# A change to a kernel

A Trainium2 kernel in Tile. Each change is traced through the code before it is run; then its result is given, and at the end why.

## The inputs

From the reference program:

~~~python
D_MODEL = 1024
BATCH = 1
SEQ = 1024
DEPTH = 1
CHUNK = 64
Q_BLOCK = 128
MIX_WIDTH = D_MODEL
GLA_WIDTH = MIX_WIDTH // 2
DSA_WIDTH = MIX_WIDTH - GLA_WIDTH
GLA_HEADS = 4
GLA_DV = GLA_WIDTH // GLA_HEADS
GLA_DK = GLA_DV // 2
GLA_QK = GLA_HEADS * GLA_DK
GLA_LOWRANK = 16
GLA_TAU = 16.0
DSA_HEADS = 8
DSA_DH = DSA_WIDTH // DSA_HEADS
IDX_HEADS = 8
IDX_DIM = 64
TOPK_MAX = 256
D_FF = 2816
LN_EPS = 1e-5
RMS_EPS = 1e-6
DEEPNORM_ALPHA = (2.0 * DEPTH) ** 0.25
DEEPNORM_BETA = (8.0 * DEPTH) ** -0.25
IN_SPLITS = (GLA_QK, GLA_QK, GLA_WIDTH, GLA_WIDTH, GLA_LOWRANK,
             DSA_WIDTH, DSA_WIDTH, DSA_WIDTH, IDX_HEADS * IDX_DIM, IDX_DIM, IDX_HEADS)
IN_TOTAL = 2 * GLA_QK + 2 * GLA_WIDTH + GLA_LOWRANK + 3 * DSA_WIDTH + IDX_HEADS * IDX_DIM + IDX_DIM + IDX_HEADS
kernel_name = "hymba_gla_dsa_macaron_deepnorm"
_drawn_inputs = setup_inputs
def setup_inputs(seed: int = 0) -> dict:
    key = jax.random.key(seed)
    ks = jax.random.split(key, 17)
    nrm = lambda k, shape, fan_in, gain=1.0: jax.random.normal(k, shape, jnp.float32) * (gain * fan_in ** -0.5)
    return {
        "x": jax.random.normal(ks[0], (BATCH, SEQ, D_MODEL), jnp.float32),
        "w_in": nrm(ks[1], (DEPTH, D_MODEL, IN_TOTAL), D_MODEL),
        "w_gla_a2": nrm(ks[2], (DEPTH, GLA_LOWRANK, GLA_QK), GLA_LOWRANK),
        "b_gla_a": 0.1 * jax.random.normal(ks[3], (DEPTH, GLA_QK), jnp.float32),
        "gla_norm_g": 1.0 + 0.02 * jax.random.normal(ks[4], (DEPTH, GLA_DV), jnp.float32),
        "w_out": nrm(ks[5], (DEPTH, MIX_WIDTH, D_MODEL), MIX_WIDTH, DEEPNORM_BETA),
        "ffn1_w_gu": nrm(ks[6], (DEPTH, D_MODEL, 2 * D_FF), D_MODEL),
        "ffn1_w_down": nrm(ks[7], (DEPTH, D_FF, D_MODEL), D_FF, DEEPNORM_BETA),
        "ffn2_w_gu": nrm(ks[8], (DEPTH, D_MODEL, 2 * D_FF), D_MODEL),
        "ffn2_w_down": nrm(ks[9], (DEPTH, D_FF, D_MODEL), D_FF, DEEPNORM_BETA),
        "ln1_g": 1.0 + 0.02 * jax.random.normal(ks[10], (DEPTH, D_MODEL), jnp.float32),
        "ln1_b": 0.02 * jax.random.normal(ks[11], (DEPTH, D_MODEL), jnp.float32),
        "ln2_g": 1.0 + 0.02 * jax.random.normal(ks[12], (DEPTH, D_MODEL), jnp.float32),
        "ln2_b": 0.02 * jax.random.normal(ks[13], (DEPTH, D_MODEL), jnp.float32),
        "ln3_g": 1.0 + 0.02 * jax.random.normal(ks[14], (DEPTH, D_MODEL), jnp.float32),
        "ln3_b": 0.02 * jax.random.normal(ks[15], (DEPTH, D_MODEL), jnp.float32),
    }
def setup_inputs(seed=0):
    import zlib
    import numpy as np
    out = dict(_drawn_inputs(seed))
    spreads = {}
    factors = {'b_gla_a': 6.666,
     'gla_norm_g': 24.136,
     'ln2_g': 2.863,
     'ln2_b': 2.716,
     'ln3_g': 8.246,
     'ln3_b': 8.229}
    for name, (base, spread) in spreads.items():
        noise = np.random.default_rng([zlib.crc32(name.encode()), seed]).standard_normal(out[name].shape)
        drawn = base * np.exp(spread * noise) if base else spread * noise
        out[name] = __import__('jax').numpy.asarray(drawn.astype(out[name].dtype))
    for name, factor in factors.items():
        out[name] = (out[name] * factor).astype(out[name].dtype)
    return out
~~~

## The kernel

This version passes the check below. Parts that the changes do not touch are left out, as marked.

~~~python
from contextlib import ExitStack, contextmanager
import concourse.bass as bass
import concourse.tile as tile
from concourse import mybir
from concourse.masks import make_identity
F32 = mybir.dt.float32
F32R = mybir.dt.float32r
BF16 = mybir.dt.bfloat16
F16 = mybir.dt.float16
I32 = mybir.dt.int32
U8 = mybir.dt.uint8
AF = mybir.ActivationFunctionType
# ... lines 13 to 15 left out
P = 128
T = 1024
D = 1024
KD = D // P
FF = 2816
NF = FF // P
NB = T // P
# ... lines 23 to 54 left out
        raw = self.raw(f"raw{i}")
# ... lines 56 to 72 left out
        return pool.tile([P, 1024], F32, tag="raw", name=name, bufs=2)
# ... lines 74 to 81 left out
def v_cols(t):
    return t.rearrange("p (k f) -> p k f", k=KD)
# ... lines 84 to 89 left out
class Block:
    def __init__(self, ctx, tc, aps):
# ... lines 92 to 100 left out
        self.wpool = E(tc.tile_pool(name="wpool", bufs=1))
        self.ps_pj = E(tc.tile_pool(name="ps_pj", bufs=2, space=PSUM))
# ... lines 103 to 110 left out
        self.fill = []
# ... lines 112 to 114 left out
    def in_order(self, *engines):
        body = self.nc.cur_bb.bb.instructions
        last = body[-1]
        yield
        body = self.nc.cur_bb.bb.instructions
        start = next(k for k in reversed(range(len(body))) if body[k] is last) + 1
# ... lines 121 to 132 left out
    def any_order(self):
        last = self.nc.cur_bb.bb.instructions[-1]
        yield
        body = self.nc.cur_bb.bb.instructions
        start = next(k for k in reversed(range(len(body))) if body[k] is last) + 1
        self.loose.update(i.name for i in body[start:])
    def uid(self, s):
        self._ntile += 1
        return f"{s}_{self._ntile}"
    def new_half(self, slot, names=("xh", "xl"), shape=(P, KD, HT), dt=F32R):
# ... lines 143 to 145 left out
    def new_xT(self, slots=(0, 1)):
        halves = [self.new_half(i) for i in slots]
        return [[h[j] for h in halves] for j in range(2)]
    def split_T(self, src, b, xT, k0=0, k1=KD):
# ... lines 150 to 195 left out
    def two_sums(self, hl, first, second):
        for i, name in enumerate((first, second)):
            self.sums[name] = [t[:, 4 * i : 4 * i + 4, :] for t in hl]
    def turn_in(self, src, j, name):
        pt = self.ps_tp.tile([P, 4, P], F32, tag="tp", name=self.uid("tp"))
# ... lines 201 to 203 left out
    def feed(self, b, t):
        names = ("12", "22") if b >= NB // 2 else ("11", "21")
        for i, name in enumerate(names):
# ... lines 207 to 214 left out
    def plain_weights(self, r):
        out = {}
        for k, t in enumerate(r, 1):
# ... lines 218 to 222 left out
    def quad_weights(self, r, out):
        G = self.nc.gpsimd
        a11, a21, a12, a22 = [t[:, :, f * P : (f + 1) * P] for t in r for f in range(2)]
        for srcs in ((("A11", a11), ("A12", a12)), (("A22", a22),)):
            hl = [t.rearrange("p (s k f) -> p s k f", s=2, k=4) for t in self.w.pair(self.uid("q"))]
            for i, (name, src) in enumerate(srcs):
# ... lines 229 to 234 left out
        yield
        for names, t in ((("S4", "S1"), r[1]), (("S2", "S3"), r[0])):
            hl = [q.rearrange("p (k f) -> p k f", k=4) for q in self.w.pair(self.uid("q"))]
            for i, name in enumerate(names):
                out[name] = [q[:, :, i * P : (i + 1) * P] for q in hl]
            self.w.split(hl, t)
    def product(self, bank, left, right, start=True, stop=True):
# ... lines 242 to 244 left out
        for k in range(4):
# ... lines 246 to 249 left out
            while self.fill and self.fill[0][0] <= self.step:
                self.fill.pop(0)[1]()
# ... lines 252 to 255 left out
    def c_tile(self, cp, name):
        i = self.made_c % sum(n for _, n in cp)
# ... lines 258 to 260 left out
    def quad(self, a, weights, ps, cp):
# ... lines 262 to 267 left out
        def tile(name):
            return self.c_tile(cp, name)
# ... lines 270 to 273 left out
        yield
        for _ in weights:
            pass
# ... lines 277 to 287 left out
        yield c11, c12, c21, c22
    def gate_up(self, w_gu, first, fills, ps, cp, h_dram, w_down, t_dram):
        nc = self.nc
        V = nc.vector
        def fill(items):
            assert not self.fill
            self.step = 0
            self.fill = list(items)
        def quad(g, i):
            a = {}
            w = self.quad_weights(self.quad_raw(w_gu, i * FF + 2 * g * P), a)
            next(w)
            return self.quad(a, w, ps, cp)
        def store(g, h, spare):
# ... lines 302 to 308 left out
            for m, (name, _) in enumerate(self.DOWN):
# ... lines 310 to 312 left out
        fill(fills[0])
        h = {}
        for c in "12":
            for i, a in enumerate(first):
                banks = [self.bank(ps) for _ in range(2)]
# ... lines 318 to 326 left out
        fill(fills[1])
        begun = quad(1, 0)
        next(begun)
        assert not self.fill
        yield
        store(0, [h[f, c] for f in range(2) for c in "12"], [self.c_tile(cp, "s") for _ in range(3)])
# ... lines 333 to 360 left out
    def down(self, w_down, h_dram, t_dram, ps, load, after_block, after_all=None, ordered=None):
# ... lines 362 to 384 left out
        def add(bank, r, m, i):
# ... lines 386 to 388 left out
            for n, (left, right) in enumerate(((lh, wh), (lh, wl), (ll, wh))):
# ... lines 390 to 394 left out
        def stat(b, c):
            if b not in stats:
                stats[b] = self.small.tile([P, 2, 6], F32, tag="stats", name=self.uid("st"), bufs=NB)
# ... lines 398 to 441 left out
        for m, (name, _) in enumerate(self.DOWN):
            pools = ((self.ps_tp, "tp"), (self.ps_pj, "pj")) if m % 2 else ((ps, "z"), (ps, "y"))
            out = [pool.tile([P, 512], F32, tag=t, name=self.uid("pd"), bufs=2) for pool, t in pools for _ in range(2)]
# ... lines 445 to 467 left out
    def mixer_units(self, w_in, w_out):
# ... lines 469 to 481 left out
        def gla_units(p):
            u["gq", p] = add(v_cols, [(whole, cols(C_GQ + p * P))])
            u["gk", p] = add(v_cols, [(whole, cols(C_GK + p * P))])
# ... lines 485 to 527 left out
    def proj_feat(self, u, i, xT, m=P):
        return list(self.proj_steps(u, i, xT, m))[-1]
    def proj_steps(self, u, i, xT, m=P):
        nc = self.nc
        xh, xl = xT[0][i], xT[1][i]
        wh, wl = self.w.get(u)
        pt = self.ps_pj.tile([P, 512], F32, tag="pj", name=self.uid("pf"))
        for k in range(KD):
            nc.tensor.matmul(pt[:m], wh[:, k, :m], xh[:, k, :], start=(k == 0), stop=False)
            nc.tensor.matmul(pt[:m], wh[:, k, :m], xl[:, k, :], start=False, stop=False)
            nc.tensor.matmul(pt[:m], wl[:, k, :m], xh[:, k, :], start=False, stop=(k == KD - 1))
            yield pt
    def proj_tok(self, u, b, xT):
        return list(self.tok_steps(u, b, xT))[-1]
    def tok_steps(self, u, b, xT):
        nc = self.nc
        cols = slice((b % 4) * P, (b % 4) * P + P)
        xh, xl = xT[0][b // 4], xT[1][b // 4]
        pt = self.ps_pj.tile([P, 512], F32, tag="pj", name=self.uid("pt"))
        for k in range(KD):
            wh, wl = self.w.get(u + k // 2)
            nc.tensor.matmul(pt, xh[:, k, cols], wh[:, k % 2, :], start=(k == 0), stop=False)
            nc.tensor.matmul(pt, xh[:, k, cols], wl[:, k % 2, :], start=False, stop=False)
            nc.tensor.matmul(pt, xl[:, k, cols], wh[:, k % 2, :], start=False, stop=(k == KD - 1))
            yield pt
    def index_parts(self, u, xT, ip, mT, between, later):
# ... lines 554 to 558 left out
        for i in range(2):
# ... lines 560 to 569 left out
            next(between, None)
            for t in range(4):
# ... lines 572 to 578 left out
                next(between, None)
            for _ in between:
                pass
            if i == 0:
                yield
                between = later.pop()((ik_hi, ik_lo, iq))
        yield ik_hi, ik_lo, iq
# ... lines 586 to 594 left out
    def index_scores(self, b, parts, wI, ip, sp, ps, scores):
# ... lines 596 to 600 left out
        for c0 in range(0, n, w):
            for h in range(8):
# ... lines 603 to 614 left out
                if h == 3:
                    yield
            yield
        nc.gpsimd.memset(sc[0:64, n - 64 : n], NEG)
    def search_keys(self, scores, keep, sp, tp):
# ... lines 620 to 627 left out
        for gi, grp in enumerate(((2, 3, 4, 5), (6,), (7,))):
            s = {"blocks": grp, "act": gi >= 1, "id": gi, "n": (grp[-1] + 1) * P}
            t = keep.tile([P, 3, len(grp)], I32, name=f"search{gi}")
            s.update((k, t[:, j, :]) for j, k in enumerate(("ge", "thr", "cnt")))
            state.append(s)
        def count(s, value):
            count = s["cnt"].bitcast(F32)
            for j, b in enumerate(s["blocks"]):
# ... lines 636 to 662 left out
        for s in state:
            for j, b in enumerate(s["blocks"]):
# ... lines 665 to 674 left out
        above = self.small.tile([P, 1], F32, tag="mx", name=self.uid("above"))
# ... lines 676 to 724 left out
    def gla_pair(self, p, g, gp, go, sgp, ps, masks, consts, o_dram):
# ... lines 726 to 729 left out
        az = [gp.tile([P, HT], F32, tag="ee", name=self.uid("az"), bufs=2) for _ in range(2)]
# ... lines 731 to 757 left out
        yield
        gq, gk, gv, gg = g[p]
        states = [None]
        ebl = gp.tile([P, NB], F32, tag="ebl", name=self.uid("ebl"), bufs=2)
        nc.scalar.activation(ebl, bT.rearrange("p (b t) -> p b t", t=P)[:, :, P - 1], AF.Exp, scale=1.0 / 16)
        def turned_keys(i):
# ... lines 764 to 772 left out
            nc.gpsimd.tensor_mul(ke, gk[:, ts], el)
# ... lines 774 to 780 left out
        def states_of(i, kt):
            last = NB - 1 - 4 * i
            pkv = self.ps_tp.tile([P, 4, P], F32, tag="tp", name=self.uid("pkv"))
            for j in range(min(4, last)):
                for h in range(2):
                    rows = slice(h * 64, h * 64 + 64)
                    nc.tensor.matmul(
                        pkv[rows, j, :], kt[:, j, rows], gv[:, 4 * i + j, h * P : (h + 1) * P], start=True, stop=True
# ... lines 789 to 798 left out
        for i in range(2):
            ts = slice(i * HT, (i + 1) * HT)
            if not p:
                kt = turned_keys(i)
                yield
                states_of(i, kt)
                yield
            at = go.tile([P, 4, 2, P], F32, tag="at", name=self.uid("at"), bufs=1)
            for step, L in enumerate((0, 64, 32, 16, 8, 4, 2, 1)):
                if p and L == 4:
                    kt = turned_keys(i)
                if L == 8:
                    eb = gp.tile([P, HT], F32, tag="ee", name=self.uid("eb"), bufs=2)
                    nc.scalar.activation(eb, bT[:, ts], AF.Exp, scale=1.0 / 16)
                    V.tensor_mul(qe[0][:HP], gq[:HP, ts], eb[:HP])
                    nc.gpsimd.tensor_mul(qe[1][HP:], gq[HP:, ts], eb[HP:])
                if L == 0:
                    qk = kz[1]
                    nc.gpsimd.tensor_mul(qk, gk[:, ts], gq[:, ts])
# ... lines 818 to 827 left out
                    yield
# ... lines 829 to 837 left out
                kv, qv, ev, zv = [
                    t.rearrange("p (n s l) -> p n s l", s=2, l=L) for t in (gk[:, ts], gq[:, ts], ee, kk)
# ... lines 840 to 865 left out
                yield
            if p == 1 and i == 1:
                po = [self.ps_pj.tile([P, 4, P], F32, tag="pj", name=self.uid("po")) for _ in range(2)]
            else:
                po = [t.tile([P, 4, P], F32, tag="ps", name=self.uid("po")) for t in ps]
            for j in range(4):
                b = 4 * i + j
                tk = slice(j * P, (j + 1) * P)
                for h in range(2):
                    vcols = slice(h * P, (h + 1) * P)
                    nc.tensor.matmul(po[h][:, j, :], at[:, j, h, :], gv[:, b, vcols], start=True, stop=(b == 0))
# ... lines 877 to 879 left out
                if j % 2:
                    yield
            for h in range(2):
                ss = go.tile([P, 4], F32, tag="ss", name=self.uid("ss"), bufs=2)
                og = sgp.tile([P, 4, P], F32, tag=f"og{h}", name=self.uid("og"))
                sq = go.tile([P, P], BF16, tag="sq", name=self.uid("sq"), bufs=1)
# ... lines 886 to 888 left out
                rs = go.tile([P, 4], F32, tag="grs", name=self.uid("grs"), bufs=2)
                self.rsqrt(rs, ss, 4)
                for j in range(4):
                    V.scalar_tensor_tensor(
# ... lines 893 to 895 left out
                        gg[:, 4 * i + j, h * P : (h + 1) * P],
# ... lines 897 to 903 left out
                yield
# ... lines 905 to 916 left out
    def attend(self, kst, vt, bias, q_dram, qp, ep, tp, rp, ps, begin, end):
# ... lines 918 to 920 left out
        def logits(x):
            if x >= 8 * NB:
# ... lines 923 to 932 left out
            pl = ps.tile([P, 2, 512], F32, tag="lg", name=self.uid("lg"), bufs=2)
# ... lines 934 to 972 left out
                out[b] = self.ps_pj.tile([P, 4, P], F32, tag="pj", name=self.uid("pv"))
# ... lines 974 to 996 left out
        with self.in_order():
            for x in range(3):
                logits(x)
            for p in range(4 * NB):
                b, q = divmod(p, 4)
                if q == 0:
                    cat = begin(b)
                    if b + 1 < NB and b + 1 not in self.q_tiles:
# ... lines 1005 to 1014 left out
    def run(self):
# ... lines 1016 to 1022 left out
        q_dram, k_dram = [
            [[self.dram.tile([512, HT], F32, name=f"{t}_{s}{i}") for s in ("hi", "lo")] for i in range(2)]
# ... lines 1025 to 1027 left out
        with tc.tile_pool(name="masks", bufs=1, reuse_waits="tile") as mkp:
# ... lines 1029 to 1036 left out
        firsts, seconds = range(NB // 2), range(NB // 2, NB)
        def front(n, first, blocks, held, left, ps, early, fed):
# ... lines 1039 to 1041 left out
            def turned(j, name):
                src = {"T1": (j, 0), "T3": (j + 4, 0), "T2": (j + 4, 1), "T4": (j, 1)}
                src.update({"21": (j, 1), "12": (j + 4, 0), "22": (j + 4, 1)})
                def item():
# ... lines 1046 to 1050 left out
                    if (j, name) == (0, "T1"):
                        held.pop().close()
                        pool = left.enter_context(tc.tile_pool(name=f"t1_{n}", bufs=1, reuse_waits="tile"))
                        self.sums["T1"] = [pool.tile([P, 4, HT], F32R, name=f"t1{p}_{n}") for p in ("h", "l")]
# ... lines 1055 to 1059 left out
            def spread(at, gap, items):
                return [(at + int(gap * i), turned(*item)) for i, item in enumerate(items)]
# ... lines 1062 to 1076 left out
            next(work)
            return work
        def back(n, ps, src, norm, after_block, *more):
            kept, st = ExitStack(), ExitStack()
            pools = {
                t: x.enter_context(tc.tile_pool(name=f"{t}{n}", bufs=1, side="right", reuse_waits="tile"))
# ... lines 1083 to 1085 left out
            def load():
                acc = [pools["acc_a" if b < 4 else "acc_b"].tile([P, D], F32, name=f"acc{n}_{b}") for b in range(NB)]
                for b in range(NB):
                    nc.sync.dma_start(acc[b], src[b * P : (b + 1) * P, :])
                ln.extend(self.bcast_row(pools["ln"], a[f"{norm}_{t}"], f"{t}_bc") for t in ("g", "b"))
                return acc, [pools["u"].tile([P, HT], F32, name=f"u{n}_{r}") for r in range(4)]
# ... lines 1092 to 1096 left out
        def two_pools(name):
            held, tiles = [], {}
            for which, bs in (("first", firsts), ("second", seconds)):
                held.append(ExitStack())
                pool = held[-1].enter_context(tc.tile_pool(name=f"{name}_{which}", bufs=1, side="right", reuse_waits="tile"))
                tiles.update((b, pool.tile([P, D], F32, name=f"{name}{b}")) for b in bs)
            return held, tiles
        def half_pair(pool, name):
            return [pool.tile([P, KD, HT], F32R, name=f"{name}{p}") for p in ("h", "l")]
# ... lines 1106 to 1114 left out
        with ExitStack() as st:
            xp = st.enter_context(tc.tile_pool(name="sums1", bufs=1, reuse_waits="tile"))
            for names in (("11", "21"), ("22", "12"), ("T2", "T3")):
                self.two_sums(half_pair(xp, f"b{names[0]}_"), *names)
# ... lines 1119 to 1134 left out
            for _ in work:
                pass
        xp_stack = ExitStack()
        self.xpool = xp_stack.enter_context(tc.tile_pool(name="xpool", bufs=1, reuse_waits="tile"))
        x1T = self.new_xT()
# ... lines 1140 to 1143 left out
        rest, kept = back(1, ps_ff, x[0], "ln1", norm1, lambda b, k, acc: self.split_T(acc[b], b, x1T, k, k + 4), ordered)
        ff_stack.close()
        cat_stack = ExitStack()
        with ExitStack() as s2:
# ... lines 1148 to 1151 left out
            nc.gpsimd.memset(one, 1.0)
            for b in range(TOPK // P):
                nc.gpsimd.memset(bias[b], 0.0)
                nc.gpsimd.memset(bias[b][0:64, b * P + 64 : (b + 1) * P], DROP)
            with ExitStack() as s3:
                mp = s3.enter_context(tc.tile_pool(name="mix", bufs=1, reuse_waits="tile"))
                ps = [
                    s3.enter_context(tc.tile_pool(name=f"ps_mix{i}", bufs=2, space=PSUM, reuse_waits="tile"))
                    for i in range(2)
                ]
                mT = mp.tile([P, T], F32, name="mT")
                wa2 = mp.tile([P, 256], F32, name="wa2")
                nc.sync.dma_start(wa2[R_GA : R_GA + 16, :], a["w_gla_a2"][0])
                ba = mp.tile([P, 2], F32, name="ba")
                nc.sync.dma_start(ba, a["b_gla_a"][0].rearrange("(t p) -> p t", p=P))
                gn = mp.tile([P, P], F32, name="gn")
                nc.sync.dma_start(gn, a["gla_norm_g"].to_broadcast([P, P]))
                ones = mp.tile([P, 1], F32, name="onesf")
                nc.gpsimd.memset(ones, 1.0)
                s4 = ExitStack()
                ip = [s4.enter_context(tc.tile_pool(name="idx0", bufs=1, reuse_waits="tile"))]
                rest, acc = rest
                def turned():
                    for b in range(4, NB):
                        rest[b - 4]()
                        if b > 4:
                            self.split_T(acc[b - 1], b - 1, x1T)
                        yield
                    self.split_T(acc[b], b, x1T)
                scores, later = {}, []
                parts = self.index_parts(um, x1T, ip, mT, turned(), later)
                next(parts)
                kept.close()
                raw_stack.close()
                ip += [s4.enter_context(tc.tile_pool(name=f"idx{i}", bufs=1, reuse_waits="tile")) for i in (1, 2)]
                wI = ip[2].tile([P, NB, 8], F32, name="wI")
                def early(parts):
                    self.index_weights(mT, wI, 0)
                    for b in range(TOPK // P, 4):
                        yield from self.index_scores(b, parts, wI, ip[2], sp, ps, scores)
                later.append(early)
                parts = next(parts)
                ordered.close()
                gqk = s3.enter_context(tc.tile_pool(name="gqk", bufs=1, side="right", reuse_waits="tile"))
                sgp = s3.enter_context(tc.tile_pool(name="stage", bufs=2, side="right", reuse_waits="tile"))
                def stage_split(pt, dst, t, i):
                    part = [sgp.tile([P, 512], F32R, tag=f"og{j}", name=self.uid("part")) for j in range(2)]
                    nc.scalar.activation(part[0], pt, AF.Copy)
                    nc.vector.tensor_sub(part[1], pt, part[0])
                    for j in range(2):
                        nc.sync.dma_start(dst[i][j][t * P : (t + 1) * P, :], part[j].bitcast(F32))
                def dk_items():
                    for t, u in enumerate(um["dk"]):
                        self.w.need(u, u)
                        for i in range(2):
                            stage_split(self.proj_feat(u, i, x1T), k_dram, t, i)
                            yield
                tkp = s3.enter_context(tc.tile_pool(name="search", bufs=1, side="right", reuse_waits="tile"))
                with s4:
                    self.index_weights(mT, wI, 1)
                    side = dk_items()
                    for b in range(4, NB):
                        for _ in range(2):
                            next(side)
                        for _ in self.index_scores(b, parts, wI, ip[2], sp, ps, scores):
                            pass
                tp = s3.enter_context(tc.tile_pool(name="topk", bufs=1, reuse_waits="tile"))
                gp = s3.enter_context(tc.tile_pool(name="gla", bufs=1, reuse_waits="tile"))
                go = s3.enter_context(tc.tile_pool(name="gla_out", bufs=1, reuse_waits="tile"))
                qz = [gp.tile([P, HT // 2], F32, name=f"qz{j}") for j in range(2)]
                kz = [gp.tile([P, HT], F32, name=f"kz{j}") for j in range(2)]
                heads = gp.tile([P, 2], F32, name="heads")
                nc.gpsimd.memset(heads, 0.0)
                for h in range(2):
                    nc.gpsimd.memset(heads[h * 64 : h * 64 + 64, h : h + 1], 1.0)
                qe = [go.tile([P, HT], F32, name=f"qe{h}") for h in range(2)]
                for h in range(2):
                    nc.gpsimd.memset(qe[h][(1 - h) * HP : (2 - h) * HP], 0.0)
                consts = (mT, wa2, ba, ones, heads, kz, qz, qe)
                g_in = {}
                def gla_items(p):
                    gq = gqk.tile([P, T], F32, tag="gq", name=f"gq{p}", bufs=1)
                    gk = gqk.tile([P, T], F32, tag="gk", name=f"gk{p}", bufs=1)
                    for dst, u, sc in ((gq, um["gq", p], 0.125), (gk, um["gk", p], 1.0)):
                        self.w.need(u, u)
                        for i in range(2):
                            pt = self.proj_feat(u, i, x1T)
                            nc.scalar.activation(dst[:, i * HT : (i + 1) * HT], pt, AF.Copy, scale=sc)
                            yield
                    gv = go.tile([P, NB, 256], F32, tag="gv", name=f"gv{p}", bufs=1)
                    gg = go.tile([P, NB, 256], F32, tag="gg", name=f"gg{p}", bufs=1)
                    g_in[p] = (gq, gk, gv, gg)
                    u = um["gvg", p]
                    self.w.need(u, u + 3)
                    for b in range(NB):
                        for pt in self.tok_steps(u, b, x1T):
                            yield
                        nc.scalar.activation(gv[:, b, :], pt[:, 0:256], AF.Copy)
                        nc.scalar.activation(gg[:, b, :], pt[:, 256:512], AF.Copy)
                    nc.scalar.activation(gg, gg, AF.Silu)
                    for b in range(0, NB, 2):
                        gv2 = gg[:, b : b + 2, :].rearrange("p b (h f) -> p (b h) f", h=2)
                        (nc.vector if p else nc.gpsimd).tensor_mul(gv2, gv2, gn.unsqueeze(1).to_broadcast([P, 4, P]))
                def dv_items():
                    u = um["dv"]
                    self.w.need(u, u + 3)
                    for b in range(NB):
                        st = sgp.tile([P, 512], F32, tag="og0", name=self.uid("stage"))
                        nc.scalar.activation(st, self.proj_tok(u, b, x1T), AF.Copy)
                        nc.sync.dma_start(dv_dram[b // 4][b % 4 * P : (b % 4 + 1) * P, :], st)
                        yield
                def dq_steps():
                    for i in range(2):
                        for t, u in enumerate(um["dq"]):
                            for pt in self.proj_steps(u, i, x1T):
                                yield
                            stage_split(pt, q_dram, t, i)
                def gla(p):
                    return self.gla_pair(p, g_in, gp, go, sgp, ps, masks, consts, og_dram)
                for _ in gla_items(0):
                    pass
                self.interleave(dv_items(), gla(0), 3)
                items = gla_items(1)
                for _ in range(4):
                    next(items)
                side = gla(1)
                next(side)
                def fill():
                    yield from items
                    self.w.need(um["dq"][0], um["dq"][3])
                    yield from dq_steps()
# ... lines 1283 to 1296 stand in the diff
                        b, scores[b], found[b], one, lambda: tp.tile([P, T], F32, tag="work", name=self.uid("keep"), bufs=1)
                    )
            vp0 = cat_stack.enter_context(tc.tile_pool(name="att_v0", bufs=1, side="right", reuse_waits="tile"))
            catp = cat_stack.enter_context(tc.tile_pool(name="cat", bufs=4, side="right", reuse_waits="tile"))
            q0, e0, e1, tp, q1, e2, vp, rp = [
                s2.enter_context(tc.tile_pool(name=n, bufs=1, reuse_waits="tile"))
                for n in ("att_q0", "att_e0", "att_e1", "att_t", "att_q1", "att_e2", "att_v1", "att_r")
            ]
            kst = self.new_half(0, shape=(P, 4, T))
            ep = (e0, e1, e2)
            qp = []
            for i, pool in enumerate((q0, q1)):
                qq = pool.tile([P, 8, P], F32R, name=f"qq{i}")
                ql = pool.tile([P, 2, 4, P], F32R, name=f"ql{i}")
                for e in range(2):
                    nc.gpsimd.memset(ql[64 - e * 64 : 128 - e * 64, e, :, :].bitcast(F32), 0.0)
                qp.append((qq, ql))
                self.load_q(i, q_dram, qp[i])
            vt = [p.tile([P, 4, 512], F32, name=f"vt{i}") for i, p in enumerate((vp0, vp))]
            def load_keys(i):
                cs = slice(i * HT, (i + 1) * HT)
                for e in range(2):
                    for j in range(2):
                        r0 = 64 * (e ^ j)
                        src = k_dram[i][j].rearrange("(q e d) t -> e d q t", e=2, d=64)
                        nc.sync.dma_start(kst[e][r0 : r0 + 64, :, cs].bitcast(F32), src[e])
                nc.sync.dma_start(vt[i], dv_dram[i].rearrange("(b t) f -> t b f", t=P))
            load_keys(0)
            c0 = self.new_half(1)
            cat = []
            with tc.tile_pool(name="ps_att", bufs=1, space=PSUM, reuse_waits="tile") as ps:
                def begin(b):
                    c = catp.tile([P, D], F32, tag="cat", name=self.uid("cat"))
                    cat.append(c)
                    nc.sync.dma_start(c[:, 0:512], og_dram[b * P : (b + 1) * P, :])
                    if b == 1:
                        load_keys(1)
                    return c
                def end(b, c):
                    if b < 4:
                        self.split_cat(c, b, [[c0[0]], [c0[1]]])
                    if 0 < b < 5:
                        if b == 1:
                            self.w.need(um["out"][0], um["out"][0] + 3)
                        half = x1_dram[(b - 1) * P : b * P, 0:512]
                        xh = scores[NB - 1][:, 512:]
                        nc.sync.dma_start(xh, half)
                        pt = self.proj_tok(um["out"][0], b - 1, [[c0[0]], [c0[1]]])
                        nc.vector.scalar_tensor_tensor(xh, xh, ALPHA, pt, ALU.mult, ALU.add)
                        nc.sync.dma_start(half, xh)
                self.attend(kst, vt, bias, q_dram, qp, ep, tp, rp, ps, begin, end)
        with ExitStack() as st, ExitStack() as ff_stack:
            xp = st.enter_context(tc.tile_pool(name="sums2", bufs=1, reuse_waits="tile"))
            ln_stack = ExitStack()
            lp = ln_stack.enter_context(tc.tile_pool(name="ln2", bufs=1, reuse_waits="tile"))
            g_bc = self.bcast_row(lp, a["ln2_g"], "g_bc")
            b_bc = self.bcast_row(lp, a["ln2_b"], "b_bc")
            c1 = self.new_half(0)
            catT = [[c0[j], c1[j]] for j in range(2)]
            u = um["out"][0]
            self.w.need(u, u + 3)
            for b in range(4, NB):
                self.split_cat(cat[b], b, catT)
                half = x1_dram[b * P : (b + 1) * P, 0:512]
                xh = lp.tile([P, 512], F32, tag="xh", name=self.uid("x1h"), bufs=2)
                nc.sync.dma_start(xh, half)
                pt = self.proj_tok(u, b, catT)
                nc.vector.scalar_tensor_tensor(xh, xh, ALPHA, pt, ALU.mult, ALU.add)
                nc.sync.dma_start(half, xh)
            cat_stack.close()
            raw_stack = more_raw(2)
            held, acc = two_pools("x2_")
            for b in range(NB):
                nc.sync.dma_start(acc[b], x1_dram[b * P : (b + 1) * P, :])
            u = um["out"][1]
            self.w.need(u, u + 3)
            raw = [self.quad_raw(a["ffn2_w_gu"][0], c) for c in (0, FF)]
            first = [self.plain_weights(raw[0])]
            self.two_sums(half_pair(xp, "b2_"), "11", "21")
            self.turn = 0
# ... lines 1377 to 1379 left out
            for b in range(NB):
# ... lines 1381 to 1393 left out
            for _ in work:
                pass
# ... lines 1396 to 1404 left out
    def interleave(self, main, side, n, rest=True):
        for _ in main:
            for _ in range(n):
                next(side, None)
        if rest:
            for _ in side:
                pass
# ... lines 1412 to 1449 left out
~~~

## The check

Each version is built for the chip and then run in the instruction-level simulator with its race detector on. The run must end, and the outputs must be finite and agree with the reference within bounds. A version can fail by a data race, a semaphore race, a deadlock, NaN or inf, wrong values, a read of memory that it has not written, or a refusal by the build. The simulator fills memory that was never written with NaN and refuses most reads of bytes that still belong to an earlier tile. Tile gives a tile its slot at its first write; tiles of one tag take their slots in the order in which the code first writes them, while other ready work may be reordered; a deadlock over slots is found when the kernel is built. The race detector takes semaphore waits and drains, with what follows from them, as order. Queue order serves between TensorE's matmuls and transposes, except in the row-tile case below; on another engine it does not order a compute instruction's write after an earlier compute instruction's read, whatever the distance. It also counts as data races, when nothing orders them, two engines on one PSUM bank and 32-partition quadrant, reads included; two matmuls from different row tiles of one tiling mode into one bank and quadrant; and two Pool instructions in which different Q7 cores both read or both write the same 16 partitions, the cores being counted from each operand's start partition. A wait on an engine's compute instruction covers its earlier compute instructions. Most reads of SBUF or PSUM bytes last written under another tensor's name are refused, padding included.

## Change 1, to the kernel above

~~~diff
--- before.py
+++ after.py
@@ -1283,14 +1283,14 @@
                 fill = fill()
                 with self.in_order():
                     next(fill)
-                    for n in (7,) * 8 + (8, 0, 0, 0) + (6,) * 8:
+                    for n in (7,) * 8 + (8, 0, 0, 0) + (7,) * 7 + (9,):
                         next(side)
                         for _ in range(n):
                             next(fill)
-                    for _ in fill:
-                        pass
                     for _ in side:
                         pass
+                for _ in fill:
+                    pass
                 found = self.search_keys(scores, bp, tkp, tp)
                 for b in scores:
                     bias[b] = self.keep_keys(
~~~

### Trace

1. The diff has one hunk with two edits.
 - The third part of the count tuple goes from `(6,) * 8` to `(7,) * 7 + (9,)`. The number of trips stays 20. The edit changes how `fill` (the rest of `gla_items(1)`, then `dq_steps`) interleaves with `side = gla(1)`. It touches PSUM tag "pj" in `ps_pj` (bufs=2), tags og0/og1 in `sgp` (bufs=2), weight units and `q_dram`.
 - `for _ in fill: pass` moves from before the drain of `side` to after it, and outside `self.in_order()`.

2. Yields in `fill`. `gla_items(1)` yields 2×2 = 4 times for gq/gk, and `for _ in range(4): next(items)` consumes those. Then NB × KD = 64 yields follow from `tok_steps`. `dq_steps` yields 2 × len(um["dq"]) × 8. The line `self.w.need(um["dq"][0], um["dq"][3])` and the 512 rows of `q_dram` in 128-row pieces give 4 units, so 64 yields. The total is 128.

3. Calls to `next(fill)`.
 - Before: 1 + 56 + 8 + 48 = 113, and the drain took the remaining 15 yields and the tail.
 - After: 1 + 56 + 8 + 49 + 9 = 123.
 - Does `next(fill)` raise StopIteration? 123 ≤ 128, so it does not. `next(side)` is called 20 times in both versions.

4. Position at the end of the loop. Calls 1 to 64 are the gv/gg projections. Call 65, the last of trip 9, finishes the Silu and `gn` multiply and emits k=0 of the first dq projection; this part is unchanged.
 - Call 65+m is dq yield m+1.
 - After trip 13: call 72, yield 8, the last k of projection (i=0, t=0). Its `stage_split` is not yet emitted.
 - After trip 16: call 93, yield 29, projection 3 at k=4.
 - After trip 19: call 114, yield 50.
 - After trip 20: call 123, yield 59 = 7×8 + 3. Projection 7 (i=1, t=3) has k=0,1,2 emitted.
 - Its tile `pt = self.ps_pj.tile([P, 512], F32, tag="pj", name=self.uid("pf"))` is written and holds one of two "pj" slots. Its release needs k=3..7 and `stage_split`, which now stand in the moved drain.

5. What is left in `side`? Per half, the L loop has 8 steps with one `yield` each, in the `L == 0` step the conditional one (the lines around it are left out). Then come 2 yields in the `j` loop and 2 in the `h` loop.
 - Half i=0 therefore has at least 12 yields. The 8 + 1 + 3 = 12 trips fit this, with three zero counts around the output stage.
 - The last 8 trips fit the L steps of i=1. The line `po = [self.ps_pj.tile(... tag="pj" ...) for _ in range(2)]` under `if p == 1 and i == 1` runs only after at least 12 + 8 = 20 yields, at call 21 or later.
 - So it runs in `for _ in side`.

6. Do the slots suffice? The "pj" tag has 2 slots, and "pf" of projection 7 holds one.
 - At j=0, h=0, `nc.tensor.matmul(po[h][:, j, :], at[:, j, h, :], ...)` writes po[0], which takes the other slot once projection 6 has been read by its `stage_split`. That call was emitted at yield 57.
 - At h=1, po[1] needs a slot. It must wait for the release of "pf" or of po[0].
 - po[0] is released only after its matmuls for j=1..3 and its readers in the `h` loop. In code order those stand after the first write of po[1].
 - "pf" is released only after its matmuls k=3..7, which are written after the whole `in_order` block.
 - Before the change, `fill` was drained first, so both slots could come free ahead of `po`. That line is gone.

7. Can reordering break the cycle? All three first writes are in tag order: pf, po[0], po[1]. The matmuls k=3..7 are not first writes and lie outside the block. If nothing chained them behind it, the scheduler could issue them while po[1] waits, run `stage_split`, and free the slot.
 - Their operands are `x1T` and the weights from `self.w.get(u)`, already obtained. `stage_split` takes new og0/og1 tiles, `part`. In code order these now follow `og = sgp.tile(..., tag=f"og{h}")` of i=1.
 - First writes in a tag follow code order, so part[1] (tag og1) is first written after `og` for h=1. That `og` is written from po[1].
 - `nc.vector.tensor_sub(part[1], pt, part[0])` is the last reader of "pf". So the release of pf needs og1, og1 needs po[1], and po[1] needs a slot.

8. The other way out is the release of po[0]. Its matmuls j=1..3 follow the first write of po[1] inside `in_order()`. The body of `in_order` (lines 121 to 132) is left out. The printed part collects the block's instructions from `start`, to order them. With TensorE held in code order, po[0] cannot finish before po[1] starts, and the cycle is closed.

9. Remaining places. No new operands or tiles appear. `q_dram` is still fully written before `load_q`. Accumulation groups in "pf" and "po" sit in separate tiles, so they use separate banks.

10. Weighing. Three "pj" tiles are live against two slots. The pf route is closed by tag order on og1, and the po[0] route is closed by the ordered block. The residual doubt is which engines `in_order()` chains without arguments. A slot deadlock is expected to be found at build, before any simulation.

Verdict before the run: it deadlocks (chance of passing: 10 in 100).

### Result

The version deadlocked.

~~~text
DeadlockException: Deadlock detected!
Tile po_1083_8771 (needed by I-8773, InstMatmult from kernel.py::876) is waiting for a slot of tag 'pj' of pool 'ps_pj' (bufs=2); all of that tag's slots are held by pf_1081_8760, po_1082_8770.
Tile lg_1325_9627 (needed by I-9628, InstMatmult from kernel.py::937) is waiting for a slot of tag 'lg' of pool 'ps_att' (bufs=2); all of that tag's slots are held by lg_1317_9609, lg_1321_9618.
Tile rw_1831_11674 (needed by I-11675, InstDMACopy from kernel.py::212) is waiting for a slot of tag 'raw' of pool 'wpool' (bufs=2); all of that tag's slots are held by raw36_11662, rw_1829_11670.
If the tiles on a line above must be live at the same time, raise bufs= for their tag or give some of them another tag.
  line 1446, in kernel: with tile.TileContext(nc, schedule_with_timeline_sim=True) as tc:
~~~

## Why change 1 failed

Another version passed the same check. Against the failing version:

~~~diff
--- before.py
+++ after.py
@@ -1232,26 +1232,30 @@
                 def gla_items(p):
                     gq = gqk.tile([P, T], F32, tag="gq", name=f"gq{p}", bufs=1)
                     gk = gqk.tile([P, T], F32, tag="gk", name=f"gk{p}", bufs=1)
+                    gv = go.tile([P, NB, 256], F32, tag="gv", name=f"gv{p}", bufs=1)
+                    gg = go.tile([P, NB, 256], F32, tag="gg", name=f"gg{p}", bufs=1)
+                    g_in[p] = (gq, gk, gv, gg)
                     for dst, u, sc in ((gq, um["gq", p], 0.125), (gk, um["gk", p], 1.0)):
                         self.w.need(u, u)
                         for i in range(2):
                             pt = self.proj_feat(u, i, x1T)
                             nc.scalar.activation(dst[:, i * HT : (i + 1) * HT], pt, AF.Copy, scale=sc)
                             yield
-                    gv = go.tile([P, NB, 256], F32, tag="gv", name=f"gv{p}", bufs=1)
-                    gg = go.tile([P, NB, 256], F32, tag="gg", name=f"gg{p}", bufs=1)
-                    g_in[p] = (gq, gk, gv, gg)
                     u = um["gvg", p]
                     self.w.need(u, u + 3)
                     for b in range(NB):
-                        for pt in self.tok_steps(u, b, x1T):
-                            yield
+                        for k, pt in enumerate(self.tok_steps(u, b, x1T)):
+                            if k < KD - 1:
+                                yield
                         nc.scalar.activation(gv[:, b, :], pt[:, 0:256], AF.Copy)
                         nc.scalar.activation(gg[:, b, :], pt[:, 256:512], AF.Copy)
+                        if b < NB - 1:
+                            yield
                     nc.scalar.activation(gg, gg, AF.Silu)
                     for b in range(0, NB, 2):
                         gv2 = gg[:, b : b + 2, :].rearrange("p b (h f) -> p (b h) f", h=2)
                         (nc.vector if p else nc.gpsimd).tensor_mul(gv2, gv2, gn.unsqueeze(1).to_broadcast([P, 4, P]))
+                    yield
                 def dv_items():
                     u = um["dv"]
                     self.w.need(u, u + 3)
@@ -1263,9 +1267,11 @@
                 def dq_steps():
                     for i in range(2):
                         for t, u in enumerate(um["dq"]):
-                            for pt in self.proj_steps(u, i, x1T):
-                                yield
+                            for k, pt in enumerate(self.proj_steps(u, i, x1T)):
+                                if k < KD - 1:
+                                    yield
                             stage_split(pt, q_dram, t, i)
+                            yield
                 def gla(p):
                     return self.gla_pair(p, g_in, gp, go, sgp, ps, masks, consts, og_dram)
                 for _ in gla_items(0):
@@ -1282,8 +1288,7 @@
                     yield from dq_steps()
                 fill = fill()
                 with self.in_order():
-                    next(fill)
-                    for n in (7,) * 8 + (8, 0, 0, 0) + (7,) * 7 + (9,):
+                    for n in (7,) * 8 + (8, 0, 0, 0) + (7,) * 8:
                         next(side)
                         for _ in range(n):
                             next(fill)
~~~

The message reports a slot deadlock at build: `po_1083_8771` waits for tag 'pj' (bufs=2), whose slots are held by `pf_1081_8760` and `po_1082_8770`. The lines on 'lg' and 'raw' are likely downstream.

The rule comes from the code and the message: `if p == 1 and i == 1` needs both "pj" slots, so no projection may be half emitted there. `fill` has 128 yields, and the loop takes 1 + 56 + 8 + 49 + 9 = 123. The last dq projection stops after k=2, holding a slot, and its remaining matmuls and `stage_split` now follow `for _ in side`. In the passing kernel `for _ in fill: pass` stood before that drain and emitted them first.

`stage_split` releases "pf", but its og1 `part` is first written after the `og` of h=1, which presumably is written from po[1] (the operands stand in left-out lines). po[0] is likely held by the ordered block; the message does not name the cycle.

The other version puts a `yield` after `stage_split(pt, q_dram, t, i)` and makes 56 + 8 + 56 = 120 calls: 64 for gv/gg, 56 = 7 × 8 for dq. Seven projections are complete and the eighth has not begun, so both slots can come free. That cures the cycle.

On a chip. The build stops while the instructions are being ordered, so no program exists and nothing reaches a chip.

The trace in hindsight. Steps 4, 6 and 7 decided it: call 123 is dq yield 59 = 7 × 8 + 3, and the message names one "pf" and one "po" as holders, as step 6 derived. Step 5 rested on left-out lines for the yield count of `gla_pair`; the consecutive names `pf_1081_8760`, `po_1082_8770`, `po_1083_8771` confirm that `po` follows the last "pf". Step 7 assumed that the left-out lines write `og` from po[1]. Step 8 rested on the unseen body of `in_order`; the result shows that po[0] is not released in time, without naming the edge that holds it.

To carry over. When a change moves the drain of an interleaved generator or alters its step counts, count the yields to find which tile is left half written at the stopping point. Add that tile to those of the same tag that the other generator needs next, compare with `bufs`, and follow its last reader through any other shared tag.
